# A change to a kernel

A Trainium2 kernel in raw Bass. Each change is traced through the code before it is run; then its result is given, and at the end why.

## The inputs

From the reference program:

~~~python
D_MODEL = 1024
BATCH = 1
SEQ = 256
DEPTH = 2
HEAD_DIM = 64
EPS = 1e-6
A_HEADS = 4
A_PATTERNS = ((128, 1), (512, 4), (2048, 16))
A_BLOCK = 128
ROPE_THETA = 500000.0
ROPE_DIM = HEAD_DIM // 4
R_HEADS = 4
R_QK_DIM = 64
R_V_DIM = 128
R_CHUNK = 128
R_ROPE_THETA = 10000.0
S_CHANNELS = 256
S_GROUP = 16
S_GROUPS = S_CHANNELS // S_GROUP
S_STATE = 64
A_WIDTH = A_HEADS * HEAD_DIM
R_WIDTH = R_HEADS * R_V_DIM
MIX_WIDTH = A_WIDTH + R_WIDTH + S_CHANNELS
IN_SPLITS = (A_WIDTH, A_WIDTH, A_WIDTH, R_HEADS * R_QK_DIM, R_HEADS * R_QK_DIM, R_WIDTH, R_WIDTH, S_CHANNELS)
IN_COLS = sum(IN_SPLITS)
D_FF = 2816
N_EXPERTS = 8
TOP_K = 2
D_FF_EXPERT = 3584
kernel_name = "hybrid_dilated_retention_s5_moe_block"
_drawn_inputs = setup_inputs
def setup_inputs(seed: int = 0) -> dict:
    key = jax.random.key(seed)
    ks = iter(jax.random.split(key, 32))
    f32 = jnp.float32
    L = DEPTH
    NE = (DEPTH + 1) // 2
    NO = DEPTH // 2
    G, P = S_GROUPS, S_STATE
    def nrm(shape, scale):
        return jax.random.normal(next(ks), shape, f32) * scale
    return {
        "x": nrm((BATCH, SEQ, D_MODEL), 1.0),
        "norm1_g": 1.0 + nrm((L, D_MODEL), 0.02),
        "w_in": nrm((L, D_MODEL, IN_COLS), D_MODEL ** -0.5),
        "q_norm_g": 1.0 + nrm((L, HEAD_DIM), 0.02),
        "k_norm_g": 1.0 + nrm((L, HEAD_DIM), 0.02),
        "ret_gn_g": 1.0 + nrm((L, R_WIDTH), 0.02),
        "ssm_a_re": -0.5 + nrm((L, G, P), 0.01),
        "ssm_a_im": jnp.pi * jnp.arange(P, dtype=f32)[None, None, :] + nrm((L, G, P), 0.01),
        "ssm_b_re": nrm((L, G, P, S_GROUP), (2 * S_GROUP) ** -0.5),
        "ssm_b_im": nrm((L, G, P, S_GROUP), (2 * S_GROUP) ** -0.5),
        "ssm_c_re": nrm((L, G, S_GROUP, P), 0.5),
        "ssm_c_im": nrm((L, G, S_GROUP, P), 0.5),
        "ssm_d": nrm((L, S_CHANNELS), 0.5),
        "ssm_log_dt": jax.random.uniform(next(ks), (L, G), f32, math.log(1e-3), math.log(1e-1)),
        "ssm_glu_w": nrm((L, S_CHANNELS, S_CHANNELS), S_CHANNELS ** -0.5),
        "ssm_glu_b": nrm((L, S_CHANNELS), 0.01),
        "w_out": nrm((L, MIX_WIDTH, D_MODEL), MIX_WIDTH ** -0.5),
        "norm2_g": 1.0 + nrm((L, D_MODEL), 0.02),
        "ffn_w_gate": nrm((NE, D_MODEL, D_FF), D_MODEL ** -0.5),
        "ffn_w_up": nrm((NE, D_MODEL, D_FF), D_MODEL ** -0.5),
        "ffn_w_down": nrm((NE, D_FF, D_MODEL), D_FF ** -0.5),
        "moe_router": nrm((NO, D_MODEL, N_EXPERTS), D_MODEL ** -0.5),
        "moe_w_gate": nrm((NO, N_EXPERTS, D_MODEL, D_FF_EXPERT), D_MODEL ** -0.5),
        "moe_w_up": nrm((NO, N_EXPERTS, D_MODEL, D_FF_EXPERT), D_MODEL ** -0.5),
        "moe_w_down": nrm((NO, N_EXPERTS, D_FF_EXPERT, D_MODEL), D_FF_EXPERT ** -0.5),
    }
def setup_inputs(seed=0):
    import zlib
    import numpy as np
    out = dict(_drawn_inputs(seed))
    spreads = {}
    factors = {'q_norm_g': 8.0, 'k_norm_g': 8.0, 'ssm_a_re': 39.228, 'ssm_glu_b': 22.123}
    for name, (base, spread) in spreads.items():
        noise = np.random.default_rng([zlib.crc32(name.encode()), seed]).standard_normal(out[name].shape)
        drawn = base * np.exp(spread * noise) if base else spread * noise
        out[name] = jnp.asarray(drawn.astype(out[name].dtype))
    for name, factor in factors.items():
        out[name] = (out[name] * factor).astype(out[name].dtype)
    return out
~~~

## The kernel

This version passes the check below. Parts that the changes do not touch are left out, as marked.

~~~python
from contextlib import ExitStack
import numpy as np
# ... lines 3 to 8 stand in the diff
AX_X = mybir.AxisListType.X
P = 128
SEQ, D = 256, 1024
NT = SEQ // P
KC = D // P
HD = 64
HEADS = 4
RV = 128
GROUPS, GC, STATES = 16, 16, 64
CH = 8
NCH = SEQ // CH
EPS = 1e-6
BLK = 512
PROJ = 2304
NE = 8
# ... lines 24 to 31 left out
NCONST = _at
# ... lines 33 to 39 left out
NPAR = _at
def constants():
# ... lines 42 to 53 left out
    for nm, theta, rot in (("A", 500000.0, 16), ("R", 10000.0, 64)):
        half = rot // 2
# ... lines 56 to 68 left out
    put("decay", np.stack([np.concatenate([dT[h, 0:P, :], dT[h, P:, P:]], 1) for h in range(HEADS)], 1))
    put("sg", np.stack([np.where(p < 64, -1, 1), np.where(p < 64, 1, -1)], 1))
    put("rev", np.tile(np.arange(NE, 0, -1), (P, 1)))
# ... lines 72 to 79 left out
    return mixer(0), mixer(1)
def trunk(nc, a, out):
    x, w_in, w_out = a["x"], a["w_in"], a["w_out"]
    w_gate, w_up, w_down = a["ffn_w_gate"], a["ffn_w_up"], a["ffn_w_down"]
    m_gate, m_up, m_down = a["moe_w_gate"], a["moe_w_up"], a["moe_w_down"]
    FU = w_gate.shape[2] // 256
    MU = m_gate.shape[3] // BLK
# ... lines 87 to 94 stand in the diff
    BASE = [0, MIX + FFN_TILES]
    gu_at = lambda u: MIX + 2 if u == 0 else MIX + 3 * u + 1
    d_at = lambda u: MIX + 3 * u + (5 if u < FU - 1 else 3)
    mgu_at = lambda u: 4 if u == 0 else 6 * u + 2
    md_at = lambda u: 6 * u + (10 if u < MU - 1 else 6)
    with ExitStack() as ctx:
        def sem(name):
            return ctx.enter_context(nc.semaphore(name))
# ... lines 103 to 187 stand in the diff
            v = cst[:, o:o + n]
            if len(shape) > 1:
                names = "abcd"[:len(shape)]
                v = v.rearrange(f"p ({' '.join(names)}) -> p {' '.join(names)}",
                                **{k: s for k, s in zip(names, shape)})
            return v
        def R(l, name, *shape):
            o, n = PO[name]
            v = par[:, l, o:o + n]
            if len(shape) > 1:
                names = "abcd"[:len(shape)]
                v = v.rearrange(f"p ({' '.join(names)}) -> p {' '.join(names)}",
                                **{k: s for k, s in zip(names, shape)})
            return v
        ident = C("ident")
        x_in, cst_in, par_in, router_in = sem("x_in"), sem("cst_in"), sem("par_in"), sem("router_in")
        tile_in = [sem(f"tile_in{s}") for s in range(RA)]
        tile_used = sem("tile_used")
        mtile_in = [sem(f"mtile_in{s}") for s in range(RM)]
        mtile_used = sem("mtile_used")
        ss_ready, rstd_ready, xs_ready = sem("ss_ready"), sem("rstd_ready"), sem("xs_ready")
        nT_ps, xnT_ready = sem("nT_ps"), sem("xnT_ready")
        proj_ready, u_ready = sem("proj_ready"), sem("u_ready")
        u_out, u_in = sem("u_out"), sem("u_in")
        sincos_arg, trig_ready, poles_ready, prep_ready = (
            sem("sincos_arg"), sem("trig_ready"), sem("poles_ready"), sem("prep_ready"))
        prepT_ps, prepT_ev, K_raw, K_ready, toep_in = (
            sem("prepT_ps"), sem("prepT_ev"), sem("K_raw"), sem("K_ready"), sem("toep_in"))
        x_ps, x_sb, scan_ready, hs_ready, y_ps = (
            sem("x_ps"), sem("x_sb"), sem("scan_ready"), sem("hs_ready"), sem("y_ps"))
        perm_ps, gelu_ready, y_out, z_in = sem("perm_ps"), sem("gelu_ready"), sem("y_out"), sem("z_in")
        glu_ps, sgm_ready, mixS_ready = sem("glu_ps"), sem("sgm_ready"), sem("mixS_ready")
        sq_ready, ssq_ready, rq_ready = sem("sq_ready"), sem("ssq_ready"), sem("rq_ready")
        qk_ready, qr_ready, qkT_ps, qkT_ready = sem("qk_ready"), sem("qr_ready"), sem("qkT_ps"), sem("qkT_ready")
        s_ps, s_masked, negm_ready, exp_ready, p_ready = (
            sem("s_ps"), sem("s_masked"), sem("negm_ready"), sem("exp_ready"), sem("p_ready"))
        pT_ps, PT_ready, att_ps = sem("pT_ps"), sem("PT_ready"), sem("att_ps")
        rs_ps, AT_ready, ry_ps = sem("rs_ps"), sem("AT_ready"), sem("ry_ps")
        var_ready, rvar_ready, mixed_ready = sem("var_ready"), sem("rvar_ready"), sem("mixed_ready")
        mT_ps, mixT_ready, h1_ready = sem("mT_ps"), sem("mixT_ready"), sem("h1_ready")
        sil_ready, hT_ready, h2_ready = sem("sil_ready"), sem("hT_ready"), sem("h2_ready")
        lg_ps, lgm_ready, lge_ready, mask_ready, pos_ps, hot_ready, flag_ready = (
# ... lines 230 to 238 stand in the diff
        block = ctx.enter_context(nc.Block())
        class Steps:
            def __init__(self, eng, s):
                self.eng, self.s, self.n = eng, s, 0
            def add(self, ins):
                ins.then_inc(self.s, 1)
                self.n += 1
# ... lines 246 to 251 left out
        def _(sp):
            sp.dma_start(h[:, :, :], x[0].rearrange("(t p) d -> p t d", p=P)).then_inc(x_in, 16)
            sp.dma_start(cst, a["consts"]).then_inc(cst_in, 16)
            sp.dma_start(par[:, :, :], a["params"]).then_inc(par_in, 16)
            sp.dma_start(router, a["router"]).then_inc(router_in, 16)
            def tile(k, dst_shape, src):
                if k >= RA:
                    sp.wait_ge(tile_used, k - RA + 1)
                v = ringA[k % RA].rearrange("p (c n) -> p c n", c=dst_shape)
                sp.dma_start(v, src).then_inc(tile_in[k % RA], 16)
# ... lines 262 to 272 left out
            k0 = MIX
            tile(k0, KC, rows(w_gate[0], 0, KC, 0, 256))
            tile(k0 + 1, KC, rows(w_up[0], 0, KC, 0, 256))
            with sp.Fori(0, PAIRS) as i:
                for j in range(2):
                    for m, w in ((0, w_gate), (1, w_up), (2, w_down)):
                        kk = k0 + 2 + 3 * j + m
                        sp.wait_ge(tile_used, i * 6 + (kk - RA + 1))
# ... lines 281 to 285 left out
                        sp.dma_start(v, src).then_inc(tile_in[kk % RA], 16)
            tile(k0 + FFN_TILES - 1, 2, w_down[0].rearrange("(u c p) n -> u p c n", c=2, p=P)[FU - 1])
            mixer_tiles(1)
            def mtile(m, e):
                if m < 4:
                    kind, u, half = "gu"[m // 2], 0, m % 2
                elif m >= ET - 2:
                    kind, u, half = "d", MU - 1, m % 2
                else:
                    r = (m - 4) % 6
                    u = (m - 4) // 6 + 1
                    kind, half = "gud"[r // 2], r % 2
                    if kind == "d":
                        u -= 1
                if kind == "d":
                    r0 = (4 * u + 2 * half) * P
# ... lines 302 to 304 left out
                return 4, w[0][e, half * 4 * P:(half + 1) * 4 * P, u * BLK:(u + 1) * BLK].rearrange(
                    "(c p) n -> p c n", p=P)
            def mload(m, e):
                c, src = mtile(m, e)
                sp.dma_start(ringM[m % RM].rearrange("p (c n) -> p c n", c=c), src).then_inc(mtile_in[m % RM], 16)
            def expert_pass(ps):
                used0 = ps * NE * ET
                for m in range(RM):
                    if ps == 0 and m < RA:
                        last = max(k for k in range(BASE[1] + MIX) if k % RA == m)
                        sp.wait_ge(tile_used, last + 1)
# ... lines 316 to 330 stand in the diff
            more = sp.value_load(flag[0:1, 0:1], min_val=0, max_val=1)
            with sp.If(more > 0):
                expert_pass(1)
            sp.wait_ge(out_ready, 1)
            sp.dma_start(out[0].rearrange("(t p) d -> p t d", p=P), h[:, :, :]).then_inc(out_done, 16)
            sp.wait_ge(out_done, 16)
        def s5_setup(l, eng, lk):
            def tt(o, x0, x1, op):
                lk.add(eng.tensor_tensor(o, x0, x1, op))
            def ts(o, x0, s1, s2=None, o0=ALU.mult, o1=None):
                lk.add(eng.tensor_scalar(o, x0, s1, s2, o0, o1) if o1 is not None
                       else eng.tensor_scalar(o, x0, s1, None, o0))
            sg, sg2 = C("sg")[:, 0:1], C("sg")[:, 1:2]
            S = lambda n: pv[:, n, :]
            mag, sn, cs, rden = S(0), S(1), S(2), S(3)
            nr, f1, f2, f3, f4, fre, fim, fs, fns = (S(n) for n in range(9, 18))
            are, aim = R(l, "are"), R(l, "aim")
# ... lines 348 to 425 left out
        def _(pool):
# ... lines 427 to 512 left out
        def _(act):
# ... lines 514 to 535 left out
            def blk(l, b):
                idx = {4: 0, 0: 1, 1: 2, 2: 3, 3: 4}[b]
                act.wait_ge(tile_used, BASE[l] + 2 * (idx + 1))
                for t in range(NT):
                    bank = {4: 4, 0: 0, 1: 2, 2: 4, 3: 0}[b] + t
                    if b == 4:
                        s.activation(proj[:, t, 2048:2304], PB[bank][:, 0:256], ACT.Silu).then_inc(proj_ready, 1)
                    elif b == 3:
                        s.activation(proj[:, t, 1536:1792], PB[bank][:, 0:256], ACT.Copy).then_inc(proj_ready, 1)
                        s.activation(proj[:, t, 1792:2048], PB[bank][:, 256:512], ACT.Silu).then_inc(proj_ready, 1)
                    else:
                        s.activation(proj[:, t, b * BLK:(b + 1) * BLK], PB[bank], ACT.Copy).then_inc(proj_ready, 1)
            norm(0)
            trig(0)
            for l in range(2):
# ... lines 551 to 557 left out
                s.activation(xs[:, :, 0:512], proj[:, :, 0:512], ACT.Square).then_inc(sq_ready, 1)
                blk(l, 1)
                for q in range(4):
                    act.wait_ge(prepT_ps, 8 * l + q + 1)
                    s.activation(Wl[:, 4 * q:4 * q + 4, :].rearrange("p a b -> p (a b)"), PB[6 + q % 2],
                                 ACT.Copy).then_inc(prepT_ev, 1)
                for q in range(4):
                    act.wait_ge(prepT_ps, 8 * l + 4 + q + 1)
                    s.activation(Kall[0:GC, 4 * q:4 * q + 4, :, :].rearrange("p g a b -> p (g a b)"),
                                 PB[6 + q % 2][0:GC, :], ACT.Copy).then_inc(K_raw, 1)
                blk(l, 2)
                for q in range(2):
                    act.wait_ge(qkT_ps, 4 * l + q + 1)
                    s.activation(qkT[:, 2 * q:2 * q + 2, :].rearrange("p a b -> p (a b)"), PB[2 + q],
                                 ACT.Copy).then_inc(qkT_ready, 1)
                blk(l, 3)
                for t in range(NT):
                    for hh in range(HEADS):
# ... lines 576 to 578 left out
                        s.activation(E[:, hh, c0:c1], E[:, hh, c0:c1], ACT.Exp,
                                     bias=st[:, 88 + 4 * t + hh:89 + 4 * t + hh]).then_inc(exp_ready, 1)
                for q in range(2):
                    act.wait_ge(qkT_ps, 4 * l + 2 + q + 1)
                    s.activation(qkT[:, 4 + 2 * q:6 + 2 * q, :].rearrange("p a b -> p (a b)"), PB[4 + q],
                                 ACT.Copy).then_inc(qkT_ready, 1)
                act.wait_ge(y_ps, l + 1)
                s.activation(G.rearrange("p a b -> p (a b)"), PB[7], ACT.Gelu_apprx_tanh).then_inc(gelu_ready, 1)
                for hh in range(HEADS):
                    act.wait_ge(pT_ps, 4 * l + hh + 1)
                    s.activation(PT[:, hh, :], PB[2 + hh % 2][:, 0:384], ACT.Copy).then_inc(PT_ready, 1)
                for j in range(2):
                    act.wait_ge(glu_ps, l + 1)
                    s.activation(sgm[:, j, :, :].rearrange("p a b -> p (a b)"), PB[6][:, 256 * j:256 * j + 256],
                                 ACT.Sigmoid, bias=R(l, "glub")[:, j:j + 1]).then_inc(sgm_ready, 1)
                for c in range(6):
                    act.wait_ge(mT_ps, 3 * l + c // 2 + 1)
                    src = PB[c // 2][:, 256 * (c % 2):256 * (c % 2) + 256]
                    if c < 2:
                        s.activation(xnT[:, c, :], src, ACT.Copy).then_inc(mixT_ready, 1)
                    else:
                        s.activation(xnT[:, c, :], src, ACT.Copy,
                                     scale=R(l, "gn")[:, c - 2:c - 1]).then_inc(mixT_ready, 1)
                act.wait_ge(h1_ready, 4 * (l + 1))
                norm(2 * l + 1)
                if l == 0:
                    trig(1)
                    def silu(used, p):
                        act.wait_ge(tile_used, used)
                        s.activation(fsil[p], PB[p], ACT.Silu).then_inc(sil_ready, 1)
                    silu(gu_at(0), 0)
                    silu(gu_at(1), 1)
                    with act.Fori(0, PAIRS - 1) as i:
                        for j in range(2):
                            act.wait_ge(hT_ready, i * 2 + (j + 1))
                            silu(i * 6 + gu_at(j + 2), j)
                    act.wait_ge(hT_ready, FU - 2)
                    silu(gu_at(FU - 1), 0)
# ... lines 617 to 652 stand in the diff
            with act.If(more > 0):
                expert_pass(1)
        @block.vector
        def _(dve):
            lk = Steps(dve, dve_step)
            v = nc.vector
            dve.wait_ge(par_in, 16)
# ... lines 660 to 663 left out
            for l in range(2):
                PR = 12 * l
                for f in range(2):
# ... lines 667 to 669 left out
                    v.tensor_copy(uTr[:, f, :, :].rearrange("p s k -> p k s"),
                                  PB[6 + f][:, 0:256].rearrange("p (k s) -> p k s", s=CH)).then_inc(u_ready, 1)
# ... lines 672 to 685 left out
                def rope(col, half, cos, sin, tmp, done, val):
                    n = 8 * half
                    for t in range(NT):
# ... lines 689 to 700 left out
                        v.tensor_tensor(x1, q[0], q[1], ALU.subtract).then_inc(done, 1)
                        v.tensor_tensor(x2, q[2], q[3], ALU.add).then_inc(done, 1)
                        dve.wait_ge(done, val + 2 * t + 2)
# ... lines 704 to 707 left out
                v.tensor_copy(flat(xsb), PB[6]).then_inc(x_sb, 1)
# ... lines 709 to 714 left out
                if l:
                    dve.wait_ge(y_out, 16 * CH * l)
                v.tensor_tensor_scan(flat(G), flat(mg), flat(t1), 0.0, ALU.mult, ALU.add).then_inc(scan_ready, 1)
# ... lines 718 to 725 left out
                v.tensor_tensor(Hs[:, :, 1:NCH + 1], t1, t2, ALU.subtract).then_inc(hs_ready, 1)
                for hh in range(HEADS):
                    dve.wait_ge(s_ps, 4 * l + hh + 1)
                    if hh == 0:
                        dve.wait_ge(toep_in, 16 * CH * (l + 1))
# ... lines 731 to 796 left out
                if l == 0:
                    def product(val, p):
                        dve.wait_ge(sil_ready, val)
                        v.tensor_tensor(fhT[p].rearrange("p a b -> p (a b)"), fsil[p], PB[2 + p],
                                        ALU.mult).then_inc(hT_ready, 1)
# ... lines 802 to 823 left out
            v.tensor_tensor(lg, PB[4][:, 0:16].rearrange("p (t e) -> p t e", t=NT), e8(S2(0)),
                            ALU.subtract).then_inc(lgm_ready, 1)
# ... lines 826 to 857 left out
            v.tensor_scalar(flag[:, 0:1], S2(11)[:, 0:1], float(P), None, ALU.is_gt).then_inc(flag_ready, 1)
            v.memset(PH[:, :, NE, :], 0.0).then_inc(first_y, 1)
            def expert_pass(ps):
                if ps:
                    lk.link(v.tensor_scalar(slot, slot, -float(P), None, ALU.add))
                for e in range(NE):
                    for t in range(NT):
                        v.tensor_scalar(PH[:, t, e, :], C("iota"), slot[:, t, e:e + 1], None,
                                        ALU.is_equal).then_inc(hot_ready, 1)
                        v.tensor_scalar(PG[:, t, e, :], C("iota"), slot[:, t, e:e + 1], gate[:, t, e:e + 1],
                                        ALU.is_equal, ALU.mult).then_inc(hot_ready, 1)
# ... lines 869 to 908 stand in the diff
            with dve.If(more > 0):
                expert_pass(1)
            v.memset(rt[:, 0:16], 0.0).then_inc(out_ready, 1)
        @block.tensor
        def _(pe):
            m = nc.tensor.matmul
            tr = nc.tensor.transpose
            pe.wait_ge(cst_in, 16)
            def norm_turn(n):
                for q in range(4):
                    for c in range(2):
                        for t in range(NT):
                            if q == 0 and c == 0:
                                pe.wait_ge(xs_ready, NT * n + t + 1)
                            kc = 2 * q + c
                            last = tr(PB[q][:, 256 * c + 128 * t:256 * c + 128 * t + 128],
                                      xs[:, t, kc * P:(kc + 1) * P], ident)
                    last.then_inc(nT_ps, 1)
            def arrived(k):
                pe.wait_ge(tile_in[k % RA], 16 * (k // RA + 1))
            def block_of(l, b, idx):
                b0 = {4: 4, 0: 0, 1: 2, 2: 4, 3: 0}[b]
                for kh in range(2):
# ... lines 932 to 934 left out
                    for c in range(4):
                        kc = 4 * kh + c
                        if idx == 0:
                            pe.wait_ge(xnT_ready, KC * 2 * l + kc + 1)
# ... lines 939 to 950 left out
            for l in range(2):
# ... lines 952 to 975 left out
                pe.wait_ge(u_in, 16 * CH * (l + 1))
# ... lines 977 to 1088 left out
                if l == 0:
# ... lines 1090 to 1092 left out
                    def gate_up(kk, i, p, first):
                        for which in range(2):
                            w = turns_in(kk + which, i).rearrange("p (c n) -> p c n", c=KC)
                            for j in range(2):
                                for kc in range(KC):
                                    if first and which == 0 and j == 0:
                                        pe.wait_ge(xnT_ready, KC + max(kc + 1, 2))
                                    last = m(PB[2 * which + p][:, 256 * j:256 * j + 256],
                                             w[:, kc, P * j:P * (j + 1)], xnT[:, kc, :],
                                             start=kc == 0, stop=kc == KC - 1)
                            last.then_inc(tile_used, 1)
                    def down(kk, i, p, first, final):
                        w = turns_in(kk, i).rearrange("p (c n) -> p c n", c=2)
                        for j in range(2):
                            for t in range(NT):
                                for n in range(2):
                                    last = m(PB[4 + 2 * n + t], fhT[p][:, j, t * P:(t + 1) * P],
                                             w[:, j, n * BLK:(n + 1) * BLK], start=first and j == 0,
                                             stop=final and j == 1, skip_group_check=True)
                        last.then_inc(tile_used, 1)
# ... lines 1113 to 1129 left out
            for t in range(NT):
                for kc in range(KC):
                    if t == 0:
                        pe.wait_ge(xnT_ready, 3 * KC + kc + 1)
# ... lines 1134 to 1143 left out
            def expert_pass(ps):
                G0 = (NE + 1) * ps
                def gather(e):
                    for half in range(2):
                        for c in range(4):
                            kc = 4 * half + c
                            for t in range(NT):
                                hot = (PH[:, t, e, :] if isinstance(e, int)
                                       else PH[:, t, bass.ds(e, 1), :].rearrange("p a b -> p (a b)"))
                                last = m(PB[1 + 2 * half][:, 128 * c:128 * c + 128], xs[:, t, kc * P:(kc + 1) * P],
                                         hot, start=t == 0, stop=t == NT - 1)
                        last.then_inc(xg_ps, 1)
                def scatter(q):
                    t, n = q // 2, q % 2
                    m(PB[7], PTcur[:, t * P:(t + 1) * P], yb[:, n * BLK:(n + 1) * BLK],
                      start=True, stop=True).then_inc(sc_ps, 1)
                pe.wait_ge(first_y, 1)
                pe.wait_ge(hot_ready, 32 * ps + 4)
                gather(0)
                pe.wait_ge(hot_ready, 32 * ps + 32)
                for e in range(NE):
                    for t in range(NT):
                        c0 = 256 * (e % 2) + 128 * t
                        last = tr(PB[4 + e // 2][:, c0:c0 + 128], PG[:, t, e, :], ident)
                    if e % 2:
                        last.then_inc(gT_ps, 1)
                pe.wait_ge(PTg_ready, 4 * (ps + 1))
# ... lines 1171 to 1192 stand in the diff
                            last = tr(PB[6][:, 128 * k:128 * k + 128], mh[:, u % 2, 128 * k:128 * k + 128], ident)
# ... lines 1194 to 1221 stand in the diff
                    down(MU - 1)
                pe.wait_ge(yA_ready, NE + G0 + 1)
                pe.wait_ge(yD_ready, 2 * (NE + G0 + 1))
                for q in range(4):
                    if q:
# ... lines 1227 to 1234 stand in the diff
            with pe.If(more > 0):
                expert_pass(1)
_WEIGHTS = ["x", "w_in", "w_out", "ffn_w_gate", "ffn_w_up", "ffn_w_down", "moe_w_gate", "moe_w_up", "moe_w_down"]
def small_params(i):
    def cols(v):
        return v.reshape(-1, P).T
    def both(a, b):
# ... lines 1242 to 1245 left out
    for l in range(2):
        br, bi = (i[n][l].transpose(1, 0, 2).reshape(STATES, -1) for n in ("ssm_b_re", "ssm_b_im"))
        cr, ci = (i[n][l].transpose(2, 0, 1).reshape(STATES, -1) for n in ("ssm_c_re", "ssm_c_im"))
        skip = np.zeros((P, GROUPS, GC), np.float32)
        for c in range(GC):
            skip[c, :, c] = i["ssm_d"][l].reshape(GROUPS, GC)[:, c]
# ... lines 1252 to 1258 left out
    return np.ascontiguousarray(np.stack(layers, 1), dtype=np.float32)
# ... lines 1260 to 1274 left out
~~~

## The check

Each version is built for the chip and then run in the instruction-level simulator with its race detector on. The run must end, and the outputs must be finite and agree with the reference within bounds. A version can fail by a data race, a semaphore race, a deadlock, NaN or inf, wrong values, a read of memory that it has not written, or a refusal by the build. The simulator fills memory that was never written with NaN and refuses most reads of bytes that still belong to an earlier tile.

## Change 1, to the kernel above

~~~diff
--- before.py
+++ after.py
@@ -3,6 +3,7 @@
 import concourse.bass as bass
 from concourse import mybir
 F32 = mybir.dt.float32
+F32R = mybir.dt.float32r
 I32 = mybir.dt.int32
 ALU = mybir.AluOpType
 ACT = mybir.ActivationFunctionType
@@ -87,8 +88,9 @@
     assert FU % 2 == 1 and MU % 2 == 1 and FU >= 3 and MU >= 5
     PAIRS = (FU - 1) // 2
     ET = 6 * MU
-    RA, RM = 6, 14
-    assert ET % RM == 0
+    RA, RM = 6, 7
+    RS = 3
+    assert ET % RM == 0 and ET % RS == 0
     ER = ET // RM
     MIX = 14
     FFN_TILES = 3 * FU
@@ -103,85 +105,84 @@
         psum = ctx.enter_context(nc.psum_tensor("psum", [P, 8, BLK], F32))
         PB = [psum[:, b, :] for b in range(8)]
         top = [0]
-        ARENA = 52800
-        arena = ctx.enter_context(nc.sbuf_tensor("arena", [P, ARENA], F32))
-        flag = ctx.enter_context(nc.sbuf_tensor("flag", [P, 2], I32))
+        ARENA = 53152
+        base = -(-nc.sbuf_base // 64) * 64
+        flag = nc.alloc_sbuf_tensor_at("flag", [P, 2], I32, offset=base + 4 * ARENA)
         scr_u = nc.dram_tensor("scratch_u", [256, 256], F32, kind="Internal").ap()
         scr_y = nc.dram_tensor("scratch_y", [256, 256], F32, kind="Internal").ap()
-        def take(*shape, at=None):
+        def take(name, *shape, at=None, dtype=F32):
             n = int(np.prod(shape))
-            o = top[0] if at is None else at
             if at is None:
-                top[0] += n
-            assert o + n <= ARENA, (o + n, ARENA)
-            v = arena[:, o:o + n]
-            names = "abcd"[:len(shape)]
-            if len(shape) > 1:
-                v = v.rearrange(f"p ({' '.join(names)}) -> p {' '.join(names)}",
-                                **{k: s for k, s in zip(names, shape)})
-            return v
-        h = take(NT, D)
-        cst = take(NCONST)
-        par = take(2, NPAR)
-        router = take(KC, NE)
-        xs = take(NT, D)
-        xnT = take(KC, SEQ)
-        st = take(256)
+                at = top[0]
+                top[0] += -(-n // 8) * 8
+            assert at + n <= ARENA, (name, at + n, ARENA)
+            t = nc.alloc_sbuf_tensor_at(name, [P, *shape], dtype, offset=base + 4 * at)
+            return t[tuple(slice(None) for _ in range(len(shape) + 1))]
+        def take_r(name, *shape):
+            return take(name, *shape, dtype=F32R)
+        h = take("h", NT, D)
+        cst = take("cst", NCONST)
+        par = take("par", 2, NPAR)
+        router = take("router", KC, NE)
+        xs = take("xs", NT, D)
+        xnT = take("xnT", KC, SEQ)
+        st = take("st", 256)
         ringA_at = top[0]
-        ringA = [take(2048) for _ in range(RA)]
+        ringA = [take(f"ringA{k}", 2048) for k in range(RA)]
         mix_at = top[0]
-        proj = take(NT, PROJ)
+        proj = take("proj", NT, PROJ)
         qk_at = top[0]
-        qkT = take(8, SEQ)
-        take(256)
-        vt = take(GROUPS, CH + 1, GC, at=qk_at)
-        wt = take(GROUPS, CH, GC, at=qk_at)
+        qkT = take("qkT", 8, SEQ)
+        top[0] += 256
+        vt = take("vt", GROUPS, CH + 1, GC, at=qk_at)
+        wt = take("wt", GROUPS, CH, GC, at=qk_at)
         E_at = top[0]
-        E = take(HEADS, 384)
-        PT = take(HEADS, 384)
-        AT = take(HEADS, 384)
-        Wpre = take(GROUPS, CH, GC, at=E_at)
-        Kall = take(GROUPS, CH, GC, at=E_at + 2048)
-        uTr = take(2, CH, NCH)
-        U = take(GROUPS, NCH)
-        xsb = take(GROUPS, NCH)
-        t1 = take(GROUPS, NCH)
-        t2 = take(GROUPS, NCH)
-        G = take(GROUPS, NCH)
-        Hs = take(GROUPS, NCH + 1)
-        zT = take(2, CH, NCH)
-        sgm = take(2, CH, NCH)
-        cosT = take(GROUPS, NCH)
-        sinT = take(GROUPS, NCH)
-        mg = take(GROUPS, NCH)
-        Mt = take(GROUPS, CH, GC)
-        Wl = take(GROUPS, P)
-        V = take(GROUPS, CH + 1, GC)
-        Tre = take(32, CH + 1)
-        Tim = take(32, CH + 1)
-        ptmp = take(4, 256)
-        pv = take(24, GROUPS)
-        prs = take(GROUPS, CH + 1)
-        tims = take(GROUPS, CH)
-        Bb1 = take(GROUPS, GC)
-        Bb2 = take(GROUPS, GC)
+        E = take("E", HEADS, 384)
+        PT = take("PT", HEADS, 384)
+        AT = take("AT", HEADS, 384)
+        Wpre = take("Wpre", GROUPS, CH, GC, at=E_at)
+        Kall = take("Kall", GROUPS, CH, GC, at=E_at + 2048)
+        uTr = take("uTr", 2, CH, NCH)
+        U = take("U", GROUPS, NCH)
+        xsb = take("xsb", GROUPS, NCH)
+        t1 = take("t1", GROUPS, NCH)
+        t2 = take("t2", GROUPS, NCH)
+        G = take("G", GROUPS, NCH)
+        Hs = take("Hs", GROUPS, NCH + 1)
+        zT = take("zT", 2, CH, NCH)
+        sgm = take("sgm", 2, CH, NCH)
+        cosT = take("cosT", GROUPS, NCH)
+        sinT = take("sinT", GROUPS, NCH)
+        mg = take("mg", GROUPS, NCH)
+        Mt = take("Mt", GROUPS, CH, GC)
+        Wl = take("Wl", GROUPS, P)
+        V = take("V", GROUPS, CH + 1, GC)
+        Tre = take("Tre", 32, CH + 1)
+        Tim = take("Tim", 32, CH + 1)
+        ptmp = take("ptmp", 4, 256)
+        pv = take("pv", 24, GROUPS)
+        prs = take("prs", GROUPS, CH + 1)
+        tims = take("tims", GROUPS, CH)
+        Bb1 = take("Bb1", GROUPS, GC)
+        Bb2 = take("Bb2", GROUPS, GC)
         rtA = xs[:, 1, 512:1024].rearrange("p (a b) -> p a b", a=4)
-        fsil = [take(BLK, at=mix_at + 512 * i) for i in range(2)]
-        fhT = [take(2, SEQ, at=mix_at + 1024 + 512 * i) for i in range(2)]
+        fsil = [take(f"fsil{i}", BLK, at=mix_at + 512 * i) for i in range(2)]
+        fhT = [take(f"fhT{i}", 2, SEQ, at=mix_at + 1024 + 512 * i) for i in range(2)]
         moe_at = mix_at + (RM - RA) * 2048
-        ringM = ringA + [take(2048, at=mix_at + 2048 * i) for i in range(RM - RA)]
-        top[0] = moe_at
-        xgT = take(KC, P)
-        PH = take(NT, NE + 1, P)
+        ringM = ringA + [take(f"ringM{i}", 2048, at=mix_at + 2048 * i) for i in range(RM - RA)]
+        top[0] = -(-moe_at // 16) * 16
+        whi, wlo = take_r("whi", RS, 2048), take_r("wlo", RS, 2048)
+        xgh, xgl = take_r("xgh", KC, P), take_r("xgl", KC, P)
+        mhh, mhl = take_r("mhh", 2, 4, P), take_r("mhl", 2, 4, P)
+        PH = take("PH", NT, NE + 1, P)
         PG_at = top[0]
-        PG = take(NT, NE, P)
-        PTg = take(NE, SEQ)
-        PTcur = take(SEQ)
-        msil = [take(BLK, at=PG_at + BLK * i) for i in range(2)]
-        mh = take(2, BLK, at=PG_at + 2 * BLK)
-        mhT = take(2, 4, P)
-        yb = take(D)
-        rt = take(320)
+        PG = take("PG", NT, NE, P)
+        PTg = take("PTg", NE, SEQ)
+        PTcur = take("PTcur", SEQ)
+        msil = [take(f"msil{i}", BLK, at=PG_at + BLK * i) for i in range(2)]
+        mh = take("mh", 2, BLK, at=PG_at + 2 * BLK)
+        yb = take("yb", D)
+        rt = take("rt", 320)
         assert top[0] <= ARENA, top[0]
         def C(name, *shape):
             o, n = CO[name]
@@ -230,9 +231,10 @@
             sem("lg_ps"), sem("lgm_ready"), sem("lge_ready"), sem("mask_ready"), sem("pos_ps"),
             sem("hot_ready"), sem("flag_ready"))
         gT_ps, PTg_ready, first_y = sem("gT_ps"), sem("PTg_ready"), sem("first_y")
-        xg_ps, xgA_ready, xgD_ready = sem("xg_ps"), sem("xgA_ready"), sem("xgD_ready")
-        msil_ready, mh_ready, mhT_ps, mhT_ready = (
-            sem("msil_ready"), sem("mh_ready"), sem("mhT_ps"), sem("mhT_ready"))
+        xg_ps, xgh_ready, xgl_ready = sem("xg_ps"), sem("xgh_ready"), sem("xgl_ready")
+        whi_ready, wlo_ready = sem("whi_ready"), sem("wlo_ready")
+        msil_ready, mh_ready, mhT_ps, mhh_ready, mhl_ready = (
+            sem("msil_ready"), sem("mh_ready"), sem("mhT_ps"), sem("mhh_ready"), sem("mhl_ready"))
         yA_ready, yD_ready, sc_ps, sc_done, out_ready, out_done = (
             sem("yA_ready"), sem("yD_ready"), sem("sc_ps"), sem("sc_done"), sem("out_ready"), sem("out_done"))
         dve_step, act_step, pool_step, pool_z = sem("dve_step"), sem("act_step"), sem("pool_step"), sem("pool_z")
@@ -316,15 +318,15 @@
                     elif ps == 0:
                         sp.wait_ge(h1_ready, 4 * 2)
                     else:
-                        sp.wait_ge(mtile_used, used0 - RM + m + 1)
+                        sp.wait_ge(wlo_ready, used0 - RM + m + 1)
                     mload(m, 0)
                 with sp.Fori(0, NE - 1) as e:
                     for m in range(ET):
-                        sp.wait_ge(mtile_used, e * ET + (used0 + m + 1))
+                        sp.wait_ge(wlo_ready, e * ET + (used0 + m + 1))
                         n = m + RM
                         mload(n % ET, e + n // ET)
                 for m in range(ET - RM):
-                    sp.wait_ge(mtile_used, (NE - 1) * ET + used0 + m + 1)
+                    sp.wait_ge(wlo_ready, (NE - 1) * ET + used0 + m + 1)
                     mload(m + RM, NE - 1)
             expert_pass(0)
             sp.wait_ge(flag_ready, 1)
@@ -617,36 +619,54 @@
             act.wait_ge(lgm_ready, 1)
             s.activation(rt[:, 0:16], rt[:, 0:16], ACT.Exp).then_inc(lge_ready, 1)
             def expert_pass(ps):
+                n0, k0, G0 = ps * NE * MU, ps * NE * ET, ps * (NE + 1)
+                def high(e, mt):
+                    if isinstance(e, int) and k0 + e * ET + mt < RS:
+                        pass
+                    else:
+                        act.wait_ge(mtile_used, e * ET + (k0 + mt - RS + 1))
+                    act.wait_ge(mtile_in[mt % RM], e * (16 * ER) + 16 * (ps * NE * ER + mt // RM + 1))
+                    s.activation(whi[:, mt % RS, :], ringM[mt % RM], ACT.Copy).then_inc(whi_ready, 1)
+                def gathered(e):
+                    for kc in range(KC):
+                        if kc % 4 == 0:
+                            act.wait_ge(xg_ps, e * 2 + (2 * G0 + kc // 4 + 1))
+                        s.activation(xgh[:, kc, :], PB[1 + 2 * (kc // 4)][:, 128 * (kc % 4):128 * (kc % 4) + 128],
+                                     ACT.Copy, scale=R(1, "g2")[:, kc:kc + 1]).then_inc(xgh_ready, 1)
+                def silu(e, u):
+                    act.wait_ge(mtile_used, e * ET + (k0 + mgu_at(u)))
+                    if u >= 2:
+                        act.wait_ge(mh_ready, e * MU + (n0 + u - 1))
+                    s.activation(msil[u % 2], PB[u % 2], ACT.Silu).then_inc(msil_ready, 1)
+                def turned(e, u):
+                    act.wait_ge(mhT_ps, e * MU + (n0 + u + 1))
+                    s.activation(mhh[:, u % 2, :, :].rearrange("p a b -> p (a b)"), PB[6],
+                                 ACT.Copy).then_inc(mhh_ready, 1)
+                def expert(e, final):
+                    for c in range(ET):
+                        if c + RS - 1 < ET or not final:
+                            high(e, c + RS - 1)
+                        for u in range(MU):
+                            if mgu_at(u) == c + 1:
+                                silu(e, u)
+                            if u and mgu_at(u) - 2 == c + 1:
+                                turned(e, u - 1)
+                        if c + 1 == mgu_at(MU - 1):
+                            gathered(e + 1)
+                            turned(e, MU - 1)
+                    act.wait_ge(mh_ready, e * MU + (n0 + MU))
+                    act.wait_ge(mtile_used, e * ET + (k0 + ET))
+                    s.activation(yb[:, 0:BLK], PB[4], ACT.Copy).then_inc(yA_ready, 1)
+                for mt in range(RS - 1):
+                    high(0, mt)
                 for q in range(4):
                     act.wait_ge(gT_ps, 4 * ps + q + 1)
                     s.activation(PTg[:, 2 * q:2 * q + 2, :].rearrange("p a b -> p (a b)"), PB[4 + q],
                                  ACT.Copy).then_inc(PTg_ready, 1)
-                def gathered(val):
-                    act.wait_ge(xg_ps, val)
-                    for kc in range(4):
-                        s.activation(xgT[:, kc, :], PB[1][:, 128 * kc:128 * kc + 128], ACT.Copy,
-                                     scale=R(1, "g2")[:, kc:kc + 1]).then_inc(xgA_ready, 1)
-                gathered(2 * (NE + 1) * ps + 1)
-                with act.Fori(0, NE) as e:
-                    n0, k0 = ps * NE * MU, ps * NE * ET
-                    def silu(u):
-                        act.wait_ge(mtile_used, e * ET + (k0 + mgu_at(u)))
-                        s.activation(msil[u % 2], PB[u % 2], ACT.Silu).then_inc(msil_ready, 1)
-                    def turned(u):
-                        act.wait_ge(mhT_ps, e * MU + (n0 + u + 1))
-                        s.activation(mhT[:, u % 2, :, :].rearrange("p a b -> p (a b)"), PB[6],
-                                     ACT.Copy).then_inc(mhT_ready, 1)
-                    silu(0)
-                    for u in range(1, MU):
-                        if u >= 2:
-                            act.wait_ge(mh_ready, e * MU + (n0 + u - 1))
-                        silu(u)
-                        turned(u - 1)
-                    gathered(e * 2 + (2 * (NE + 1) * ps + 3))
-                    turned(MU - 1)
-                    act.wait_ge(mh_ready, e * MU + (n0 + MU))
-                    act.wait_ge(mtile_used, e * ET + (k0 + ET))
-                    s.activation(yb[:, 0:BLK], PB[4], ACT.Copy).then_inc(yA_ready, 1)
+                gathered(0)
+                with act.Fori(0, NE - 1) as e:
+                    expert(e, False)
+                expert(NE - 1, True)
             act.wait_ge(flag_ready, 1)
             more = act.value_load(flag[0:1, 0:1], min_val=0, max_val=1)
             expert_pass(0)
@@ -869,40 +889,65 @@
                 v.memset(yb[:, 0:BLK], 0.0).then_inc(yA_ready, 1)
                 v.memset(yb[:, BLK:D], 0.0).then_inc(yD_ready, 1)
                 v.memset(PTcur, 0.0).then_inc(yD_ready, 1)
-                def gathered(val):
-                    dve.wait_ge(xg_ps, val)
-                    for kc in range(4, KC):
-                        v.tensor_scalar(xgT[:, kc, :], PB[3][:, 128 * (kc - 4):128 * (kc - 3)],
-                                        R(1, "g2")[:, kc:kc + 1], None, ALU.mult).then_inc(xgD_ready, 1)
+                n0, k0, G0 = ps * NE * MU, ps * NE * ET, ps * (NE + 1)
+                s0 = 4 * G0
+                def low(e, mt):
+                    dve.wait_ge(whi_ready, e * ET + (k0 + mt + 1))
+                    v.tensor_tensor(wlo[:, mt % RS, :], ringM[mt % RM], whi[:, mt % RS, :].bitcast(F32),
+                                    ALU.subtract).then_inc(wlo_ready, 1)
+                def gathered(e):
+                    for kc in range(KC):
+                        dve.wait_ge(xgh_ready, e * KC + (KC * G0 + kc + 1))
+                        v.scalar_tensor_tensor(xgl[:, kc, :], PB[1 + 2 * (kc // 4)][:, 128 * (kc % 4):128 * (kc % 4) + 128],
+                                               R(1, "g2")[:, kc:kc + 1], xgh[:, kc, :].bitcast(F32),
+                                               ALU.mult, ALU.subtract).then_inc(xgl_ready, 1)
+                def product(e, u):
+                    dve.wait_ge(msil_ready, e * MU + (n0 + u + 1))
+                    if u >= 2:
+                        dve.wait_ge(mhT_ps, e * MU + (n0 + u - 1))
+                    v.tensor_tensor(mh[:, u % 2, :], msil[u % 2], PB[2 + u % 2], ALU.mult).then_inc(mh_ready, 1)
+                def turned(e, u):
+                    dve.wait_ge(mhh_ready, e * MU + (n0 + u + 1))
+                    v.tensor_tensor(mhl[:, u % 2, :, :].rearrange("p a b -> p (a b)"), PB[6],
+                                    mhh[:, u % 2, :, :].rearrange("p a b -> p (a b)").bitcast(F32),
+                                    ALU.subtract).then_inc(mhl_ready, 1)
                 def scattered(q, val):
                     t, n = q // 2, q % 2
                     dve.wait_ge(sc_ps, val)
                     hn = h[:, t, n * BLK:(n + 1) * BLK]
                     v.tensor_tensor(hn, hn, PB[7], ALU.add).then_inc(sc_done, 1)
+                def expert(e, final):
+                    for c in range(ET):
+                        if c + RS - 1 < ET or not final:
+                            low(e, c + RS - 1)
+                        for u in range(MU):
+                            if mgu_at(u) == c + 1:
+                                product(e, u)
+                            if u and mgu_at(u) - 2 == c + 1:
+                                if u <= 4:
+                                    if u > 1:
+                                        dve.wait_ge(sc_done, e * 4 + (s0 + u - 1))
+                                    scattered(u - 1, e * 4 + (s0 + u))
+                                turned(e, u - 1)
+                        if c + 1 == mgu_at(MU - 1):
+                            gathered(e + 1)
+                            turned(e, MU - 1)
+                    dve.wait_ge(mtile_used, e * ET + (k0 + ET))
+                    v.tensor_copy(yb[:, BLK:D], PB[5]).then_inc(yD_ready, 1)
+                    hot = PTg[:, e, :] if isinstance(e, int) else PTg[:, bass.ds(e, 1), :].rearrange("p a b -> p (a b)")
+                    v.tensor_copy(PTcur, hot).then_inc(yD_ready, 1)
                 dve.wait_ge(h1_ready, 8)
-                gathered(2 * (NE + 1) * ps + 2)
-                with dve.Fori(0, NE) as e:
-                    n0 = ps * NE * MU
-                    s0 = ps * 4 * (NE + 1)
-                    for u in range(MU):
-                        dve.wait_ge(msil_ready, e * MU + (n0 + u + 1))
-                        if u >= 2:
-                            dve.wait_ge(mhT_ps, e * MU + (n0 + u - 1))
-                        v.tensor_tensor(mh[:, u % 2, :], msil[u % 2], PB[2 + u % 2],
-                                        ALU.mult).then_inc(mh_ready, 1)
-                        if u < 4:
-                            if u:
-                                dve.wait_ge(sc_done, e * 4 + (s0 + u))
-                            scattered(u, e * 4 + (s0 + u + 1))
-                    gathered(e * 2 + (2 * (NE + 1) * ps + 4))
-                    dve.wait_ge(mtile_used, e * ET + (ps * NE * ET + ET))
-                    v.tensor_copy(yb[:, BLK:D], PB[5]).then_inc(yD_ready, 1)
-                    dve.wait_ge(PTg_ready, 4 * (ps + 1))
-                    v.tensor_copy(PTcur, PTg[:, bass.ds(e, 1), :].rearrange("p a b -> p (a b)")).then_inc(yD_ready, 1)
+                for mt in range(RS - 1):
+                    low(0, mt)
+                gathered(0)
+                dve.wait_ge(PTg_ready, 4 * (ps + 1))
+                with dve.Fori(0, NE - 1) as e:
+                    expert(e, False)
+                expert(NE - 1, True)
                 for q in range(4):
-                    dve.wait_ge(sc_done, ps * 4 * (NE + 1) + 4 * NE + q)
-                    scattered(q, ps * 4 * (NE + 1) + 4 * NE + q + 1)
-                dve.wait_ge(sc_done, (ps + 1) * 4 * (NE + 1))
+                    dve.wait_ge(sc_done, s0 + 4 * NE + q)
+                    scattered(q, s0 + 4 * NE + q + 1)
+                dve.wait_ge(sc_done, s0 + 4 * (NE + 1))
             dve.wait_ge(flag_ready, 1)
             more = dve.value_load(flag[0:1, 0:1], min_val=0, max_val=1)
             expert_pass(0)
@@ -1171,22 +1216,23 @@
                 with pe.Fori(0, NE) as e:
                     n0, s0 = ps * NE * MU, ps * 4 * (NE + 1)
                     def came(mt):
-                        pe.wait_ge(mtile_in[mt % RM], e * (16 * ER) + 16 * (ps * NE * ER + mt // RM + 1))
-                        return ringM[mt % RM]
-                    def gate_up(u):
-                        mt = 0 if u == 0 else 6 * u - 2
-                        if u >= 2:
-                            pe.wait_ge(mh_ready, e * MU + (n0 + u - 1))
-                        for which in range(2):
-                            for half in range(2):
-                                w = came(mt + 2 * which + half).rearrange("p (c n) -> p c n", c=4)
-                                for c in range(4):
-                                    kc = 4 * half + c
-                                    if u == 0 and which == 0:
-                                        pe.wait_ge(xgD_ready if half else xgA_ready, e * 4 + (4 * G0 + c + 1))
-                                    last = m(PB[2 * which + u % 2], xgT[:, kc, :], w[:, c, :],
-                                             start=kc == 0, stop=kc == KC - 1)
-                                last.then_inc(mtile_used, 1)
+                        pe.wait_ge(wlo_ready, e * ET + (ps * NE * ET + mt + 1))
+                        return whi[:, mt % RS, :], wlo[:, mt % RS, :]
+                    def three(o, ah, al, bh, bl, start, stop):
+                        m(o, ah, bh, start=start, stop=False, skip_group_check=True)
+                        m(o, ah, bl, start=False, stop=False, skip_group_check=True)
+                        return m(o, al, bh, start=False, stop=stop, skip_group_check=True)
+                    def gate_or_up(u, which):
+                        mt = (0 if u == 0 else 6 * u - 2) + 2 * which
+                        for half in range(2):
+                            wh, wl = (w.rearrange("p (c n) -> p c n", c=4) for w in came(mt + half))
+                            for c in range(4):
+                                kc = 4 * half + c
+                                if u == 0 and which == 0:
+                                    pe.wait_ge(xgl_ready, e * KC + (KC * G0 + kc + 1))
+                                last = three(PB[2 * which + u % 2], xgh[:, kc, :], xgl[:, kc, :],
+                                             wh[:, c, :], wl[:, c, :], kc == 0, kc == KC - 1)
+                            last.then_inc(mtile_used, 1)
                     def turn(u):
                         pe.wait_ge(mh_ready, e * MU + (n0 + u + 1))
                         for k in range(4):
@@ -1194,28 +1240,34 @@
                         last.then_inc(mhT_ps, 1)
                     def down(u):
                         mt = 6 * u + 8 if u < MU - 1 else 6 * u + 4
-                        pe.wait_ge(mhT_ready, e * MU + (n0 + u + 1))
+                        pe.wait_ge(mhl_ready, e * MU + (n0 + u + 1))
                         for half in range(2):
-                            w = came(mt + half).rearrange("p (c n) -> p c n", c=2)
+                            wh, wl = (w.rearrange("p (c n) -> p c n", c=2) for w in came(mt + half))
                             for c in range(2):
                                 j = 2 * half + c
                                 for n in range(2):
-                                    last = m(PB[4 + n], mhT[:, u % 2, j, :], w[:, c, n * BLK:(n + 1) * BLK],
-                                             start=u == 0 and j == 0, stop=u == MU - 1 and j == 3,
-                                             skip_group_check=True)
+                                    cols = slice(n * BLK, (n + 1) * BLK)
+                                    last = three(PB[4 + n], mhh[:, u % 2, j, :], mhl[:, u % 2, j, :],
+                                                 wh[:, c, cols], wl[:, c, cols],
+                                                 u == 0 and j == 0, u == MU - 1 and j == 3)
                             last.then_inc(mtile_used, 1)
-                    for u in range(MU):
-                        gate_up(u)
-                        if u == 0:
+                    gate_or_up(0, 0)
+                    gate_or_up(0, 1)
+                    for u in range(1, MU):
+                        if u >= 2:
+                            pe.wait_ge(mh_ready, e * MU + (n0 + u - 1))
+                        else:
+                            pe.wait_ge(xgl_ready, e * KC + (KC * G0 + KC))
                             pe.wait_ge(yA_ready, e + (G0 + 1))
                             pe.wait_ge(yD_ready, e * 2 + (2 * G0 + 2))
-                        if u < 4:
-                            if u:
-                                pe.wait_ge(sc_done, e * 4 + (s0 + u))
-                            scatter(u)
-                        if u:
-                            turn(u - 1)
-                            down(u - 1)
+                        gate_or_up(u, 0)
+                        if u <= 4:
+                            if u > 1:
+                                pe.wait_ge(sc_done, e * 4 + (s0 + u - 1))
+                            scatter(u - 1)
+                        turn(u - 1)
+                        gate_or_up(u, 1)
+                        down(u - 1)
                     pe.wait_ge(sc_done, e * 4 + (s0 + 4))
                     gather(e + 1)
                     turn(MU - 1)
@@ -1227,8 +1279,7 @@
                         pe.wait_ge(sc_done, 4 * (NE + G0) + q)
                     scatter(q)
                 pe.wait_ge(sc_done, 4 * (NE + G0 + 1))
-                pe.wait_ge(xgA_ready, 4 * (NE + G0 + 1))
-                pe.wait_ge(xgD_ready, 4 * (NE + G0 + 1))
+                pe.wait_ge(xgl_ready, KC * (NE + G0 + 1))
             pe.wait_ge(flag_ready, 1)
             more = pe.value_load(flag[0:1, 0:1], min_val=0, max_val=1)
             expert_pass(0)
~~~

### Trace

1. The diff, in order.
   - `F32R` is added. `RM` goes 14→7, and `RS = 3` is new.
   - Memory changes from one arena tensor to `alloc_sbuf_tensor_at` with names; `ARENA` is 53152.
   - New F32R tiles `whi, wlo, xgh, xgl, mhh, mhl`; `xgT` and `mhT` go.
   - New semaphores `xgh_ready, xgl_ready, whi_ready, wlo_ready, mhh_ready, mhl_ready`.
   - SP ring reuse waits on `wlo_ready`.
   - ACT: `high`, `gathered`, `silu`, `turned`, `expert`. DVE: `low` and matching functions.
   - PE: `three`, `gate_or_up`, a moved scatter and turn, and end waits on `xgl_ready`.

2. Does it fit? The old MoE part after mix_at is 16384+1024+2304+2048+2048+256+1024+1024+320 = 26432 words. The new part is 2048+12288+2048+2048+2304+2048+2048+256+1024+320 = 26432. The mixer part reaches 4608+2048+256+4608+3072+528+1024+1536+4096+2304+576+1024+384+272+512 = 26848, which was already inside 52800. Rounding to 8 or 16 words adds ten words, below the 352 extra. In bytes, 4*53152+8 = 212616 against 208 KiB = 212992, so 376 remain for the rounded `base`. The value of `nc.sbuf_base` is not printed, and no overflow is shown.

3. Do new tiles overlay live mixer bytes? `whi` and `wlo` cover mix_at+2048..14336 (`proj`, `qkT`, `E` and others). ACT's first `high` follows `act.wait_ge(lgm_ready, 1)`, which comes from DVE after PE's logits. DVE's first `low` follows `whi_ready`. The old ring loaded this range by DMA after `h1_ready` 8, so mixer readers had ended by then. `mhh` and `mhl` reach mix_at+18432 and are written only after PE turns. Closed.

4. Raw weight ring. MU = 3584/512 = 7, ET = 42, ER = 6; 42%7 = 0 and 42%3 = 0. SP reloads slot m after `wlo_ready` m+1; `low` m waits for `whi_ready` m+1, so both readers are finished. Arrival for e=0, mt=0 is 16; mt=42 wants slot 0 at 16*7 = 112, which is the next expert's first tile. One load per slot is in flight, so the Trainium skill's DMA warning about sharing a semaphore does not apply. Pass 1 starts at 336-7+1 = 330, the previous holder of slot 0. Sound.

5. Split ring of three. `high(e, mt)` waits `mtile_used` ≥ k0+42e+mt-2. At mt=2 that is 0; at mt=3 it is 1, the holder of slot 0. Pass 1, mt=0 waits 334, so tile 333 (slot 0) is finished. PE uses a tile only after `wlo_ready`, so rewriting `whi` is also ordered after DVE's read of it. `low` inherits the order through `whi_ready`.

6. Can the finer order deadlock? PE tile order is gate0 0-1, up0 2-3, gate1 4-5, scatter0, turn0, up1 6-7, down0 8-9, gate2 10-11. ACT at c=3 issues `high(5)` then `silu(0)` (used ≥ 4). At c=5 it issues `high(7)` then `turned(0)`, which needs only tiles 0-5 and `product(0)` from c=3. Tile 8 is split at c=6, later than that. At u=3: gate 16-17, turn(2), up 18-19, down(2) 20-21; `turned(2)` sits at c=17, with tiles through 19 already split. Order agrees.

7. The end of an expert is tighter. up6 ends at tile 37, and down5 takes 38-39 before `gather(e + 1)`. At c=37 both engines first make tile 39, then silu or product 6, then `gathered`. PE can therefore finish 38-39, gather, and turn 6. Tiles 40-41 are split afterwards, before down6. At c=40 and 41 tiles 42 and 43 are split for the next expert, and the final call omits them. No cycle.

8. Gather counts. Each gather adds 2 to `xg_ps`; `gathered(e+1)` waits 2(e+1)+1 and +2. It adds 8 to `xgl_ready`; gate0 of expert e waits 8e+kc+1, and the end waits 8*9 = 72 after `gathered(8)`. `PH` row 8 is zeroed before `first_y`. Pass 1 has G0=9 and starts from 72. Matches.

9. PSUM reuse.
   - PB[1] and PB[3]: odd u writes them after `xgl_ready` 8e+8 at u=1; `gather(e+1)` follows turn(5), hence product(5).
   - PB[0] and PB[2]: the next gate0 follows turn(6), which waited product(6).
   - PB[6]: turn(u) follows down(u-1), which waited `mhl_ready`, so both copies are over.
   - PB[4] and PB[5]: down0 follows `yA_ready` and `yD_ready` at u=1.
   - PB[7]: `sc_done` u-1 is waited before scatter(u-1) for u>1; the four are finished before the gather.
   All ordered.

10. SBUF reuse. `msil`: u≥2 waits `mh_ready` u-1, and the boundary waits 7. `mh`: u≥2 waits `mhT_ps` u-1; at the boundary `turned(6)` has passed. `mhh` and `mhl` at u=6 and the next u=0 share slot 0, with down6 before turn0. `yb` and `PTcur` are rewritten after all 42 tiles, and scatter 3 was issued earlier; the skill's TensorE page has matmuls complete in program order. `xgh` is rewritten only after a gather behind every gate and up. `msil` over `PG` follows `gT_ps` 4. Closed by those waits.

11. Arithmetic and operands. `three` adds high·high, high·low and low·high; only the first carries start, at kc=0 or u=0, j=0. The omitted low·low is second order. `xgl` = PSUM*g2 - `xgh`, with one PSUM input, legal by the Trainium skill's PSUM page. Producers of F32R operands write F32R; subtractions read through `bitcast(F32)`. Each product bank is 512 FP32 values. Finite and close.

12. Could `gathered` collide in a bank? ACT reads slice kc+1 of PB[1] while DVE, released by `xgh_ready` kc+1, may read slice kc of that bank. Nothing orders these reads. The Trainium skill (PSUM bank collisions) states that even ScalarE-read with VectorE-read on one bank × quadrant raises the error on the chip. Both accesses are reads, so no bytes can race; whether the simulator's detector reports a read pair is not stated. This stays the open doubt.

13. Weighing. Counts, rings, aliases and values close. The riskiest new access is the PB[1]/PB[3] pair of reads in step 12, where `xgh_ready` orders each slice but not the bank. The riskiest new write is `whi[mt % RS]`, closed by the `mtile_used` wait. With no write in the doubtful pair, a pass is the likelier forecast; a bank conflict is the main alternative, then the SBUF margin of step 2.

Verdict before the run: it passes the check (chance of passing: 72 in 100).

### Result

The version failed with a data race.

~~~text
PsumBankConflict: PSUM bank conflict (core 0): DVE READ(psum) and the earlier Activation READ(psum) both use PSUM bank 1, partitions 0-31, and nothing orders them: the earlier instruction is Activation instruction #166 and engine DVE is only synchronized with Activation instructions through #163.
Prior Instruction I-1599 : ACT Activation out=[dt.float32r@xgh_102_set+384:[[1024, 128], [1, 128]]] in=[dt.float32@psum_set+896:[[4096, 128], [1, 128]], 0, dt.float32@par_52_set+2001:[[3980, 128], [1, 1]], 0] func=ActivationFunctionType.Copy  update:S[xgh_ready]++1
Current Instruction I-3129 : DVE TensorScalarPtr wait:S[xgh_ready]>=1 out=[dt.float32r@xgl_103_set:[[1024, 128], [1, 128]]] in=[dt.float32@psum_set+512:[[4096, 128], [1, 128]], dt.float32@par_52_set+1998:[[3980, 128], [1, 1]], dt.float32@xgh_102_set:[[1024, 128], [1, 128]]] op0=AluOpType.mult reverse0=False op1=AluOpType.subtract reverse1=False apply_transpose=False is_tensor_scalar_addr=False is_scalar_tensor_tensor=True is_tensor_tensor_scan=False negate_second_output=False  update:S[xgl_ready]++1
~~~

## Trying a fix

Step 12 found it: DVE's `kc` 0 read (`psum` +512) waits `xgh_ready` ≥ 1, covering Activation through #163; #166 is `kc` 3 (`psum` +896). DVE must wait for the four counts of a bank. `turned` already waits for its whole bank.

~~~diff
--- before.py
+++ after.py
@@ -898,5 +898,6 @@
                 def gathered(e):
                     for kc in range(KC):
-                        dve.wait_ge(xgh_ready, e * KC + (KC * G0 + kc + 1))
+                        if kc % 4 == 0:
+                            dve.wait_ge(xgh_ready, e * KC + (KC * G0 + kc + 4))
                         v.scalar_tensor_tensor(xgl[:, kc, :], PB[1 + 2 * (kc // 4)][:, 128 * (kc % 4):128 * (kc % 4) + 128],
                                                R(1, "g2")[:, kc:kc + 1], xgh[:, kc, :].bitcast(F32),
~~~

The waits become 4 and 8 above the expert's base, so all four ACT reads of `PB[1]`, then of `PB[3]`, end before DVE enters that bank. ACT may read `PB[3]` beside DVE on `PB[1]`, which are different banks. ACT's `gathered` waits only on `xg_ps`, so no cycle arises, and `xgl_ready` keeps its counts. A later overlap or F32R fault hidden by the early stop is the remaining risk. Chance of passing: 83 in 100.

The patched version passed the check.

The pass confirms that waiting for 4 and 8 above the expert's base orders both banks' reads; the patched version was not run on a chip. It cures the fault and keeps the F32R split. It gives up only the overlap of ACT and DVE inside one bank, which was the fault itself; ACT may still read `PB[3]` while DVE reads `PB[1]`.

## Why change 1 failed

The rule is order per bank × quadrant, reads against reads included, from the message and the Trainium skill's PSUM page. On a chip, overlapping reads raise `PSUM_COLLISION` and mostly return wrong data, by the same page; this kernel was not run there. Before the change ACT emptied `PB[1]` and DVE emptied `PB[3]`, so the gather copies never shared a bank.

The trace in hindsight. Step 12 found the exact pair and then let it go: "Both accesses are reads, so no bytes can race; whether the simulator's detector reports a read pair is not stated." It took a race to need a write, although the page it cited counts two reads as a collision. It had already established that nothing orders the two reads, which was enough to forecast a failure.

Step 13 repeated the error with "With no write in the doubtful pair, a pass is the likelier forecast". Step 9 ended "All ordered" after checking when PE refills `PB[1]` and `PB[3]`, not the two engines that empty them together.

The removed lines showed the change: ACT's `gathered` took `PB[1]` and DVE's took `PB[3]`, while the new pair reads both on both engines.

To carry over. When a change lets two of TensorE, ScalarE and VectorE access one PSUM bank × quadrant, check that every access by one is ordered against every access by the other, whichever slice each touches, and treat two unordered reads as a fault.
